# Low parts of the down-projection weights moved from the Pool engine to the Vector engine

A Trainium2 kernel in raw Bass, reviewed for correctness before it was run.

## The reference

~~~python
import math, functools
import jax, jax.numpy as jnp
from jax import lax
import numpy as np
D_MODEL = 1024
BATCH = 1
SEQ = 512
DEPTH = 1
DEC_BATCH = 1
DEC_SEQ = 64
PAST_LEN = 256
CHUNK = 64
QBLOCK = 128
HEAD_DIM = 64
A_HEADS = 8
A_KV_HEADS = 2
IDX_HEADS = 8
IDX_DIM = 64
B_HEADS = 4
TOPK_MAX = 256
D_FF = -(-8 * D_MODEL // (3 * 256)) * 256
ROPE_THETA = 10000.0
EPS = 1e-6
A_WIDTH = A_HEADS * HEAD_DIM
A_KV_WIDTH = A_KV_HEADS * HEAD_DIM
IDX_Q_WIDTH = IDX_HEADS * IDX_DIM
B_QK_WIDTH = B_HEADS * 2 * HEAD_DIM
B_V_WIDTH = B_HEADS * 2 * HEAD_DIM
IN_SPLITS = (A_WIDTH, A_KV_WIDTH, A_KV_WIDTH, IDX_Q_WIDTH, IDX_DIM, IDX_HEADS,
             B_QK_WIDTH, B_QK_WIDTH, B_V_WIDTH, D_MODEL, D_MODEL)
IN_COLS = sum(IN_SPLITS)
SPLIT_POINTS = tuple(sum(IN_SPLITS[:i + 1]) for i in range(len(IN_SPLITS) - 1))
IDX_SCALE = (IDX_HEADS * IDX_DIM) ** -0.5
ATTN_SCALE = HEAD_DIM ** -0.5
kernel_name = 'hybrid_dsa_diff_stream_encoder_step'
def rms_norm(x, g):
    xf = x.astype(jnp.float32)
    y = xf * lax.rsqrt(jnp.mean(xf * xf, axis=-1, keepdims=True) + EPS)
    return (y * g).astype(x.dtype)
def modulate(h, shift, scale):
    return h * (1 + scale[:, None]) + shift[:, None]
def rope(x, pos):
    half = x.shape[-1] // 2
    inv = 1.0 / (ROPE_THETA ** (jnp.arange(half, dtype=jnp.float32) / half))
    ang = pos.astype(jnp.float32)[:, None] * inv[None, :]
    shp = (ang.shape[0],) + (1,) * (x.ndim - 3) + (half,)
    cos = jnp.cos(ang).reshape(shp)
    sin = jnp.sin(ang).reshape(shp)
    x1 = x[..., :half].astype(jnp.float32)
    x2 = x[..., half:].astype(jnp.float32)
    out = jnp.concatenate([x1 * cos - x2 * sin, x2 * cos + x1 * sin], axis=-1)
    return out.astype(x.dtype)
def project(h, pos, w_in):
    bn, s, _ = h.shape
    z = h @ w_in
    qa, ka, va, qi, ki, wi, qb, kb, vb, ga, gb = jnp.split(z, SPLIT_POINTS, axis=-1)
    qa = rope(qa.reshape(bn, s, A_HEADS, HEAD_DIM), pos)
    ka = rope(ka.reshape(bn, s, A_KV_HEADS, HEAD_DIM), pos)
    va = va.reshape(bn, s, A_KV_HEADS, HEAD_DIM)
    qi = rope(qi.reshape(bn, s, IDX_HEADS, IDX_DIM), pos)
    ki = rope(ki, pos)
    qb = rope(qb.reshape(bn, s, B_HEADS, 2, HEAD_DIM), pos)
    kb = rope(kb.reshape(bn, s, B_HEADS, 2, HEAD_DIM), pos)
    vb = vb.reshape(bn, s, B_HEADS, 2 * HEAD_DIM)
    return qa, ka, va, qi, ki, wi, qb, kb, vb, ga, gb
def dsa_attend(qa, qi, wi, ka, va, ki, valid, topk):
    bn, q = qa.shape[:2]
    s = jnp.einsum('bqhd,bld->bqhl', qi, ki)
    score = jnp.einsum('bqhl,bqh->bql', jax.nn.relu(s), wi).astype(jnp.float32) * IDX_SCALE
    score = jnp.where(valid[None], score, -jnp.inf)
    top_s, top_i = lax.top_k(score, topk)
    sel_ok = jnp.isfinite(top_s)
    kg = jax.vmap(lambda kb_, ib: kb_[ib])(ka, top_i)
    vg = jax.vmap(lambda vb_, ib: vb_[ib])(va, top_i)
    qg = qa.reshape(bn, q, A_KV_HEADS, A_HEADS // A_KV_HEADS, HEAD_DIM)
    logits = jnp.einsum('bqkgd,bqjkd->bqkgj', qg, kg).astype(jnp.float32) * ATTN_SCALE
    logits = jnp.where(sel_ok[:, :, None, None, :], logits, -jnp.inf)
    p = jax.nn.softmax(logits, axis=-1)
    o = jnp.einsum('bqkgj,bqjkd->bqkgd', p.astype(vg.dtype), vg)
    return o.reshape(bn, q, A_WIDTH)
def diff_attend(qb, kb, vb, valid, lam, lam_init):
    bn, q = qb.shape[:2]
    logits = jnp.einsum('bqhcd,blhcd->bhcql', qb, kb).astype(jnp.float32) * ATTN_SCALE
    logits = jnp.where(valid[None, None, None], logits, -jnp.inf)
    p = jax.nn.softmax(logits, axis=-1)
    a = p[:, :, 0] - lam * p[:, :, 1]
    o = jnp.einsum('bhql,blhe->bqhe', a.astype(vb.dtype), vb).astype(jnp.float32)
    o = o * lax.rsqrt(jnp.mean(o * o, axis=-1, keepdims=True) + EPS) * (1.0 - lam_init)
    return o.astype(vb.dtype).reshape(bn, q, B_V_WIDTH)
def mix_prompt(qa, ka, va, qi, ki, wi, qb, kb, vb, lam, lam_init):
    bn, s = qa.shape[:2]
    nb = s // QBLOCK
    topk = min(TOPK_MAX, s // 4)
    k_chunk = jnp.arange(s) // CHUNK
    def blocks(t):
        return jnp.moveaxis(t.reshape((bn, nb, QBLOCK) + t.shape[2:]), 1, 0)
    def body(args):
        blk, qa_b, qi_b, wi_b, qb_b = args
        q_chunk = (blk * QBLOCK + jnp.arange(QBLOCK)) // CHUNK
        valid = k_chunk[None, :] <= q_chunk[:, None]
        oa = dsa_attend(qa_b, qi_b, wi_b, ka, va, ki, valid, topk)
        ob = diff_attend(qb_b, kb, vb, valid, lam, lam_init)
        return oa, ob
    oa, ob = lax.map(body, (jnp.arange(nb), blocks(qa), blocks(qi), blocks(wi), blocks(qb)))
    oa = jnp.moveaxis(oa, 0, 1).reshape(bn, s, A_WIDTH)
    ob = jnp.moveaxis(ob, 0, 1).reshape(bn, s, B_V_WIDTH)
    return oa, ob
def mix_sample(qa, ka, va, qi, ki, wi, qb, kb, vb, caches, lam, lam_init):
    c_ak, c_av, c_ik, c_bk, c_bv = caches
    ka_all = jnp.concatenate([c_ak, ka], axis=1)
    va_all = jnp.concatenate([c_av, va], axis=1)
    ki_all = jnp.concatenate([c_ik, ki], axis=1)
    kb_all = jnp.concatenate([c_bk, kb], axis=1)
    vb_all = jnp.concatenate([c_bv, vb], axis=1)
    q, l = qa.shape[1], ka_all.shape[1]
    valid = jnp.ones((q, l), dtype=bool)
    topk = min(TOPK_MAX, l // 4)
    oa = dsa_attend(qa, qi, wi, ka_all, va_all, ki_all, valid, topk)
    ob = diff_attend(qb, kb_all, vb_all, valid, lam, lam_init)
    return oa, ob
def run_layer(x, c, pos, mixer, w_ada, b_ada, g_pre_mix, g_post_mix, g_pre_ffn, g_post_ffn,
              w_in, w_o_a, w_o_b, w_out, w_gate, w_up, w_down):
    ada = jax.nn.silu(c) @ w_ada + b_ada
    sh1, sc1, gt1, sh2, sc2, gt2 = jnp.split(ada, 6, axis=-1)
    h = modulate(rms_norm(x, g_pre_mix), sh1, sc1)
    qa, ka, va, qi, ki, wi, qb, kb, vb, ga, gb = project(h, pos, w_in)
    oa, ob = mixer(qa, ka, va, qi, ki, wi, qb, kb, vb)
    m = jax.nn.sigmoid(ga) * (oa @ w_o_a) + jax.nn.sigmoid(gb) * (ob @ w_o_b)
    x = x + gt1[:, None] * rms_norm(m @ w_out, g_post_mix)
    h = modulate(rms_norm(x, g_pre_ffn), sh2, sc2)
    f = (jax.nn.silu(h @ w_gate) * (h @ w_up)) @ w_down
    x = x + gt2[:, None] * rms_norm(f, g_post_ffn)
    return x, (ka, va, ki, kb, vb)
def setup_inputs(seed: int = 0) -> dict:
    key = jax.random.key(seed)
    ks = jax.random.split(key, 32)
    D = D_MODEL
    def nrm(k, shape, scale):
        return jax.random.normal(k, shape, jnp.float32) * scale
    return {
        'x_prompt': nrm(ks[0], (BATCH, SEQ, D), 1.0),
        'x_sample': nrm(ks[1], (DEC_BATCH, DEC_SEQ, D), 1.0),
        'cache_a_k': nrm(ks[2], (DEPTH, DEC_BATCH, PAST_LEN, A_KV_HEADS, HEAD_DIM), 1.0),
        'cache_a_v': nrm(ks[3], (DEPTH, DEC_BATCH, PAST_LEN, A_KV_HEADS, HEAD_DIM), 1.0),
        'cache_idx_k': nrm(ks[4], (DEPTH, DEC_BATCH, PAST_LEN, IDX_DIM), 1.0),
        'cache_b_k': nrm(ks[5], (DEPTH, DEC_BATCH, PAST_LEN, B_HEADS, 2, HEAD_DIM), 1.0),
        'cache_b_v': nrm(ks[6], (DEPTH, DEC_BATCH, PAST_LEN, B_HEADS, 2 * HEAD_DIM), 1.0),
        'c_prompt': nrm(ks[7], (BATCH, D), 1.0),
        'c_sample': nrm(ks[8], (DEC_BATCH, D), 1.0),
        'w_ada': nrm(ks[9], (DEPTH, D, 6 * D), 0.5 * D ** -0.5),
        'b_ada': nrm(ks[10], (DEPTH, 6 * D), 0.02),
        'g_pre_mix': 1.0 + nrm(ks[11], (DEPTH, D), 0.05),
        'g_post_mix': 1.0 + nrm(ks[12], (DEPTH, D), 0.05),
        'g_pre_ffn': 1.0 + nrm(ks[13], (DEPTH, D), 0.05),
        'g_post_ffn': 1.0 + nrm(ks[14], (DEPTH, D), 0.05),
        'w_in': nrm(ks[15], (DEPTH, D, IN_COLS), D ** -0.5),
        'lam_q1': nrm(ks[16], (DEPTH, HEAD_DIM), 0.1),
        'lam_k1': nrm(ks[17], (DEPTH, HEAD_DIM), 0.1),
        'lam_q2': nrm(ks[18], (DEPTH, HEAD_DIM), 0.1),
        'lam_k2': nrm(ks[19], (DEPTH, HEAD_DIM), 0.1),
        'w_o_a': nrm(ks[20], (DEPTH, A_WIDTH, D), A_WIDTH ** -0.5),
        'w_o_b': nrm(ks[21], (DEPTH, B_V_WIDTH, D), B_V_WIDTH ** -0.5),
        'w_out': nrm(ks[22], (DEPTH, D, D), D ** -0.5),
        'w_gate': nrm(ks[23], (DEPTH, D, D_FF), D ** -0.5),
        'w_up': nrm(ks[24], (DEPTH, D, D_FF), D ** -0.5),
        'w_down': nrm(ks[25], (DEPTH, D_FF, D), D_FF ** -0.5),
    }
def reference(x_prompt, x_sample, cache_a_k, cache_a_v, cache_idx_k, cache_b_k, cache_b_v,
              c_prompt, c_sample, w_ada, b_ada, g_pre_mix, g_post_mix, g_pre_ffn, g_post_ffn,
              w_in, lam_q1, lam_k1, lam_q2, lam_k2, w_o_a, w_o_b, w_out, w_gate, w_up, w_down):
    pos_p = jnp.arange(x_prompt.shape[1])
    pos_s = cache_a_k.shape[2] + jnp.arange(x_sample.shape[1])
    yp, ys = x_prompt, x_sample
    rows_p, rows_s = [], []
    for l in range(DEPTH):
        lam_init = 0.8 - 0.6 * math.exp(-0.3 * l)
        lam = (jnp.exp(jnp.sum(lam_q1[l].astype(jnp.float32) * lam_k1[l].astype(jnp.float32)))
               - jnp.exp(jnp.sum(lam_q2[l].astype(jnp.float32) * lam_k2[l].astype(jnp.float32)))
               + lam_init)
        caches_l = (cache_a_k[l], cache_a_v[l], cache_idx_k[l], cache_b_k[l], cache_b_v[l])
        lw = (w_ada[l], b_ada[l], g_pre_mix[l], g_post_mix[l], g_pre_ffn[l], g_post_ffn[l],
              w_in[l], w_o_a[l], w_o_b[l], w_out[l], w_gate[l], w_up[l], w_down[l])
        prompt_mix = functools.partial(mix_prompt, lam=lam, lam_init=lam_init)
        sample_mix = functools.partial(mix_sample, caches=caches_l, lam=lam, lam_init=lam_init)
        yp, rp = run_layer(yp, c_prompt, pos_p, prompt_mix, *lw)
        ys, rs = run_layer(ys, c_sample, pos_s, sample_mix, *lw)
        rows_p.append(rp)
        rows_s.append(rs)
    def stack(rows, i):
        return jnp.stack([r[i] for r in rows], axis=0)
    return (yp, ys,
            stack(rows_p, 0), stack(rows_p, 1), stack(rows_p, 2), stack(rows_p, 3), stack(rows_p, 4),
            stack(rows_s, 0), stack(rows_s, 1), stack(rows_s, 2), stack(rows_s, 3), stack(rows_s, 4))
_drawn_inputs = setup_inputs
def setup_inputs(seed=0):
    import zlib
    import numpy as np
    out = dict(_drawn_inputs(seed))
    spreads = {}
    factors = {'g_post_mix': 3.707, 'g_pre_ffn': 2.902, 'g_post_ffn': 3.882}
    for name, (base, spread) in spreads.items():
        noise = np.random.default_rng([zlib.crc32(name.encode()), seed]).standard_normal(out[name].shape)
        drawn = base * np.exp(spread * noise) if base else spread * noise
        out[name] = __import__('jax').numpy.asarray(drawn.astype(out[name].dtype))
    for name, factor in factors.items():
        out[name] = (out[name] * factor).astype(out[name].dtype)
    return out
~~~

## The kernel before

This version passed the check below.

Parts that the change does not touch are left out, as marked.

~~~python
import math
from contextlib import ExitStack
import numpy as np
import concourse.bass as bass
from concourse import mybir
F32 = mybir.dt.float32
F32R = mybir.dt.float32r
ALU = mybir.AluOpType
ACT = mybir.ActivationFunctionType
AX = mybir.AxisListType
P = 128
D = 1024
KC = D // P
NS, NP_ = 64, 512
T = NS + NP_
HALF = T // 2
PAST = 256
KEYS = PAST + T
HD = 64
FF = 2816
FC = FF // P
AW, AKV, IQ, IH = 512, 128, 512, 8
BW = 512
TOPK_P, TOPK_S = min(256, NP_ // 4), min(256, (PAST + NS) // 4)
VW = AKV + BW
VWI = VW + IH
VH = VWI // 2
EPS = 1e-6
SCALE = HD ** -0.5
IDX_SCALE = (IH * HD) ** -0.5
LAM_INIT = 0.8 - 0.6 * math.exp(-0.3 * 0)
OUT_OF_REACH = -2e38
TAKEN = -3e38
FAR = 1e30
BLK_DOWN = FC // 2
KH = KC // 2
N_STD = 4
N_PAIR = FC - N_STD // 2
HX = HALF + 2
BY_VEC = (1, 3, 5)
QCOL = [0] + [NS + P * i for i in range(4)]
KCOL = [0] + [PAST + NS] * 4
NKEY = [PAST + NS, P, 2 * P, 3 * P, 4 * P]
NMOV = [max(n, 256) for n in NKEY]
NBLK = [-(-n // P) for n in NKEY]
VBLK = [0, 3, 3, 3, 3]
QUSE = [NS, P, P, P, P]
ROUNDS = [TOPK_S // 8, 0] + [TOPK_P // 8] * 3
MBOFF = [sum(NKEY[:i]) for i in range(5)]
NG = 8
NU = NG * 5
RING, RAW, RAW0 = 3, 3, 7
RAW_A = 6
RAW_V = 7
N_ADA0, N_ADA, QW = 16, 32, 256
ADA_SETS = [(0, 2, 8, 10), (4, 6, 12, 14)] + [tuple(8 * v + 2 * j for j in range(4)) for v in range(2, 6)]
GATES = [(name, d) for d in range(KC) for name in ("ga", "gb")]
FILL_B = [("qb", 1), *GATES[0:2], ("kb", 2), ("qb", 2), *GATES[2:4], ("kb", 3), ("qb", 3), *GATES[4:7],
          ("ka", 0), ("qa", 0), *GATES[7:9]]
FILL_A = [("qa", 1), GATES[9], ("qa", 2), GATES[10], ("qa", 3), *GATES[11:16]]
OT_ORDER = (4, 5, 6, 7, 0, 1, 2, 3)
OT_ACT = (4, 6)
N_FIRST = 2
# ... lines 64 to 69 left out
PRODUCTS = (("A11", "B11"), ("S2", "T2"), ("A12", "B21"), ("S1", "T1"), ("S3", "T3"), ("A22", "T4"), ("S4", "B22"))
POOL_LO = (3, 4, 5)
HI_FIRST = (0, 3, 4, 5, 1, 2, 6)
SUMS = ("S1", "S2", "S3", "S4")
N_PROD = len(PRODUCTS)
T_ORDER = ("T2", "T1", "T3", "T4")
T_MADE = ("T1", "T3", "T2", "T4")
CH = plan()
C_OUT = len(CH)
C_GU = C_OUT + KC
C_DN = C_GU + 2 * FC
AT = {c: i for i, c in enumerate(CH)}
ROPES = [c for c in CH if c[0] in ("ki", "qi", "kb", "qb", "ka", "qa")]
ROPE_AT = {c: i for i, c in enumerate(ROPES)}
KTILES = [c for c in ROPES if c[0][0] == "k"]
KT_AT = {c: i for i, c in enumerate(KTILES)}
N_KI = ROPE_AT[("qi", 3)] + 1
N_VEC = ROPE_AT[("qb", 0)] + 1
# ... lines 88 to 187 left out
def build(nc, a, o):
    with ExitStack() as ctx:
# ... lines 190 to 332 left out
        SLOT, TB, FT = 512 * 4, KH * HX * 4, T * 4
# ... lines 334 to 372 left out
        FH_AFTER = [places[t // 2][1] for t in range(FC)]
        BD = BLK_DOWN * P * 4
        rawd, n = sb("rawd", [P, 2, BLK_DOWN * P], F32, off_sraw)
        dhi0, n = sb("dhi0", [P, BLK_DOWN * P], F32R, n)
        assert n <= off_k0 + SLOT
# ... lines 378 to 381 left out
        assert n <= off_t2 + TB
        dhi, dlo = [dhi0, dhi1], [dlo0, dlo1]
        off_y = [raw_off, raw_off + 2 * FT, off_b[1] + TB, off_b[3] + TB]
        ymix = [sb(f"ymix{i}", [P, 2, T], F32, off_y[i])[0] for i in range(KC // 2)]
        sq2 = [sb(f"sq2_{i}", [P, T], F32, at_)[0] for i, at_ in enumerate((own_hi_at(A0), off_k0_lo + SLOT, off_k3))]
        g_raw = nc.dram_tensor("g_raw", (KC, P, 2, T), F32, kind="Internal").ap()
        def pb(name, shape):
            return ctx.enter_context(nc.psum_tensor(name, shape, F32))
# ... lines 390 to 394 left out
        def sem(name):
            return ctx.enter_context(nc.semaphore(name))
# ... lines 397 to 401 left out
        x_in = [sem(f"x_in{i}") for i in range(2)]
        down_in = [sem(f"down_in{i}") for i in range(2)]
        cache_in = [sem(f"cache_in{i}") for i in range(len(KTILES))]
        k_out = [sem(f"k_out{i}") for i in range(len(KTILES))]
# ... lines 406 to 452 left out
        d_lo_vec = sem("d_lo_vec")
        d_hi, d_lo = sem("d_hi"), sem("d_lo")
        first_full, first_out, sg_ready = sem("first_full"), sem("first_out"), sem("sg_ready")
        SCHED = schedule()
# ... lines 457 to 473 left out
        T_OUT = len(takers)
        takers += ["A"] * KC
        T_GU = len(takers)
        takers += ["D"] * N_STD
        T_DN = len(takers)
# ... lines 479 to 489 left out
        SPANS = ((1, 0, NS), (0, NS, T))
        HALF_SPANS = (((1, 0, NS), (0, NS, HALF)), ((0, HALF, T),))
        COLS = (slice(0, HALF), slice(HALF, T))
        S_BANK = (pvb[:, 0:HALF], lg[:, 0, 0:HALF])
# ... lines 494 to 523 left out
        def wait_down_lo(eng, d, k):
            if d:
                eng.wait_ge(d_lo, 2 * (d - 1) + k + 1)
            else:
                eng.wait_ge(d_lo_vec, k + 1)
# ... lines 529 to 615 left out
        def _(sp):
# ... lines 617 to 704 left out
            for d in range(KC):
                for k in range(2):
# ... lines 707 to 710 left out
                    else:
                        sp.wait_ge(d_lo, 2 * (d - 2) + k + 1)
                    sp.dma_start(rawd[:, k, :], a["w_d"][2 * d + k]).then_inc(down_in[k], 16)
            for h in range(2):
                for i in range(KC // 2):
# ... lines 716 to 725 left out
        def _(act):
# ... lines 727 to 1039 left out
            t_split(3)
            def silu(i):
                act.wait_ge(gt_ready, i + 1)
                for w, c0, c1 in SPANS:
                    ins = act.activation(gt[:, c0:c1], gt[:, c0:c1], ACT.Silu, bias=gbuf[:, 2, HALF + w:HALF + w + 1])
                ins.then_inc(sg_ready, 1)
            def copy_p1(i):
                act.wait_ge(st_full, made(i, 0))
                if i:
                    act.wait_ge(c21_c22, i)
                act.activation(vbuf[:, 1, :], tb[:, 0:HX], ACT.Copy).then_inc(p1_out, 1)
            def hi_down(d, k):
                act.wait_ge(down_in[k], 16 * (d + 1))
                if d:
                    wait_down(act, d - 1, k)
                else:
                    wait_pair_lo(act, N_PAIR - 1)
                    act.wait_ge(st_full, made(N_PAIR - 1, k))
                act.activation(dhi[k][:, :], rawd[:, k, :], ACT.Copy).then_inc(d_hi, 1)
            def f_whole(t0, t1):
                for t in range(t0, t1):
                    act.wait_ge(f_ready, t + 1)
                    act.wait_ge(st_full, made(N_PAIR - 1, FH_AFTER[t]))
                    act.activation(fh[t][:, :], fx[t][:, :], ACT.Copy).then_inc(f_hi, 1)
            for i in range(N_PAIR):
                if i:
                    operand_hi(i, N_PROD - 1)
                copy_p1(i)
                if i + 1 < N_PAIR:
                    operand_hi(i + 1, 0)
                if i:
                    silu(i - 1)
                if i + 1 < N_PAIR:
                    for k in range(1, N_PROD - 1):
                        operand_hi(i + 1, k)
            f_whole(0, 1)
            hi_down(0, 0)
            f_whole(1, 6)
            hi_down(0, 1)
            f_whole(6, 10)
            silu(N_PAIR - 1)
            f_whole(10, FC)
            act.activation(scratch[:, 0:1], eps[:, 0:1], ACT.Sqrt)
            act.wait_ge(gg_ready, 4)
            for d in range(KC - 1):
                hi_down(d + 1, 0)
                hi_down(d + 1, 1)
                f_tile(T_DN + d, d)
            for h in range(2):
                last_tile(T_DN + KC - 1, KC - 1, h)
        @block.gpsimd
        def _(pool):
            pool.memset(cf[:, :, :], 0.0).then_inc(consts, 1)
            pool.memset(ones[:, :], 1.0).then_inc(consts, 1)
            pool.memset(eps[:, :], EPS).then_inc(consts, 1)
            def lo(c):
                wait_raw(pool, c)
                pool.wait_ge(w_hi, c + 1)
                if c == C_GU + 1:
                    pool.wait_ge(g_out[0], 16 * KC)
                else:
                    slot_free(pool, c)
                whole, rest = parts_of(c)
                pool.tensor_tensor(rest, raw_of(c), whole.bitcast(F32), ALU.subtract).then_inc(w_lo, 1)
            for c in range(3):
                lo(c)
            pool.wait_ge(trig_in, 32)
            for s in SCHED:
                if s[0] == "end":
                    c = s[1]
                    if CH[c] not in ROPE_AT:
                        lo(c + RING)
                    else:
                        r = ROPE_AT[CH[c]]
                        if r >= N_VEC:
                            turns_of(pool, c, r)
                        lo(c + RING)
                elif s[0] == "v" and s[1] == 1:
                    pool.wait_ge(pj_act, taken(tile_of[("v", 1)], "A"))
                    pool.dma_start(o["v_p"], vt[:, 3:7, 0:VW]).then_inc(vp_out, 16)
            for d in range(KC):
                pool.wait_ge(m_hi, d + 1)
                if d == KC // 2:
                    pool.wait_ge(g_out[1], 16 * KC)
                pool.tensor_tensor(ml[:, d, :], mt[:, :], mh[:, d, :].bitcast(F32), ALU.subtract).then_inc(m_lo, 1)
                lo(AT[("wo", d)] + RING)
            pool.memset(acc1[:, :], 0.0).then_inc(acc_zero, 1)
            pool.wait_ge(m_lo, KC)
            pool.memset(hf1[0][:, :, HALF:HX], 0.0).then_inc(pads, 1)
            pool.wait_ge(acc_zero, 1)
            def squares(n, d, acc, sq):
                pool.wait_ge(ysq_ready, n * (KC + 2) + d + 1)
                if d:
                    pool.wait_ge(acc_ready, (N_SUM0 if n else KC - 1) + d)
                pool.tensor_tensor(acc[:, :], acc[:, :], sq, ALU.add).then_inc(acc_ready, 1)
            def y_tile(d):
                if d < KC - 2:
                    squares(0, d, acc1, sq1[:, d, :])
            for d in range(KC):
                if d < KC - 1:
                    lo(C_OUT + d + RING)
                y_tile(d)
            lo(C_OUT + KC - 1 + RING)
            lo(C_GU + N_STD - 1)
            for i in range(N_PAIR):
                if i:
                    pool.wait_ge(st_full, made(i - 1, 5))
                for k in POOL_LO:
                    src = operand(pool, i, k)
                    pool.wait_ge(st_hi, whole(i, k))
                    operand_free(pool, i, k)
                    pool.tensor_tensor(op_lo[k][:, :], src, op_hi[k][:, :].bitcast(F32), ALU.subtract).then_inc(st_lo, 1)
                if i == 0:
                    pool.memset(acc2[:, :], 0.0).then_inc(acc_zero, 1)
                    pool.wait_ge(acc_zero, 2)
            def lo_down(d, k):
                pool.wait_ge(down_in[k], 16 * (d + 1))
                pool.wait_ge(d_hi, 2 * d + k + 1)
                wait_down(pool, d - 1, k)
                pool.tensor_tensor(dlo[k][:, :], rawd[:, k, :], dhi[k][:, :].bitcast(F32), ALU.subtract)\
                    .then_inc(d_lo, 1)
            for d in range(KC - 1):
                lo_down(d + 1, 0)
                lo_down(d + 1, 1)
                squares(1, d, acc2, sq2[d % 3][:, :])
        @block.vector
        def _(v):
            chain = [0]
            def link(ins):
                chain[0] += 1
                ins.then_inc(dve, 1)
                v.wait_ge(dve, chain[0])
            v.wait_ge(consts, 3)
            def ada_columns(n):
                v.wait_ge(ada_cols, n + 1)
                got = tb[:, 0:QW].rearrange("p (b j c) -> p j b c", b=2, j=4)
                runs = [(0, 4)] if n >= 2 else [(0, 2), (2, 4)]
                for j0, j1 in runs:
                    g, m = ADA_SETS[n][j0], 2 * (j1 - j0)
                    ins = v.tensor_tensor(ada[:, g:g + m, :].rearrange("p (j b) c -> p j b c", b=2), got[:, j0:j1, :, 0:2],
                                          bada[:, g:g + m, :].rearrange("p (j b) c -> p j b c", b=2), ALU.add)
                ins.then_inc(ada_done, 1)
            def scale0(half):
                v.wait_ge(ada_done, half + 1)
                k0, k1 = 4 * half, 4 * half + 4
                for w in range(2):
                    v.scalar_tensor_tensor(out=gs[:, 0, k0:k1, w], in0=ada[:, KC + k0:KC + k1, w], scalar=1.0,
                                           in1=gains[:, 0, k0:k1], op0=ALU.add, op1=ALU.mult).then_inc(gs_ready, 1)
            def normalise(kc):
                v.tensor_tensor(xt[:, kc, :], xt[:, kc, :], rstd0[:, :], ALU.mult).then_inc(xn_ready, 1)
            v.wait_ge(sq_ready, 2)
            v.tensor_tensor(acc0[:, :], sq0[:, 0, :], sq0[:, 1, :], ALU.add).then_inc(acc_ready, 1)
            for kc in range(2, KC):
                v.wait_ge(sq_ready, kc + 1)
                v.wait_ge(acc_ready, kc - 1)
                v.tensor_tensor(acc0[:, :], acc0[:, :], sq0[:, kc, :], ALU.add).then_inc(acc_ready, 1)
            v.wait_ge(misc_in, 16 * 5)
            link(v.tensor_tensor(lamv[:, 0:2, :], lamv[:, 0:2, :], lamv[:, 2:4, :], ALU.mult))
            v.tensor_reduce(lam[:, 0:2], lamv[:, 0:2, :], AX.X, ALU.add).then_inc(lam_dots, 1)
            v.wait_ge(pj_act, taken(tile_of["stat0"], "A"))
            v.reciprocal(rstd0[:, :], rms0[:, :]).then_inc(rstd_ready, 1)
            v.wait_ge(rstd_ready, 1)
            for kc in range(2):
                normalise(kc)
            ada_columns(0)
            scale0(0)
            def gain_scale(n, sc):
                for w in range(2):
                    v.scalar_tensor_tensor(out=gs[:, n, :, w], in0=ada[:, sc:sc + KC, w], scalar=1.0,
                                           in1=gains[:, 2 * n, :], op0=ALU.add, op1=ALU.mult).then_inc(mod_ready, 1)
            def modulated_lo(n, hf, hi_, lo_, kc):
                v.wait_ge(h_hi, n * KC + kc + 1)
                v.tensor_tensor(lo_[:, kc, :], hf, hi_[:, kc, :].bitcast(F32), ALU.subtract).then_inc(h_lo, 1)
            def lo_h0(kc):
                modulated_lo(0, hf0[:, kc % 3, :], hh, hl, kc)
            def modulate0(kc):
                v.wait_ge(gs_ready, 2 * (kc // 4 + 1))
                v.wait_ge(xn_ready, kc + 1)
                if kc >= 3:
                    v.wait_ge(h_lo, kc - 2)
                for w, c0, c1 in SPANS:
                    ins = v.tensor_scalar(hf0[:, kc % 3, c0:c1], xt[:, kc, c0:c1], gs[:, 0, kc, w:w + 1], ada[:, kc, w:w + 1],
                                          ALU.mult, ALU.add)
                ins.then_inc(hf_ready, 1)
            for half in range(2):
                if half:
                    ada_columns(1)
                    scale0(1)
                modulate0(4 * half + 1)
                lo_h0(4 * half)
                if not half:
                    normalise(2)
                    normalise(3)
                modulate0(4 * half + 3)
                for kc in range(1, 4):
                    lo_h0(4 * half + kc)
                    if not half:
                        normalise(kc + 3)
                if not half:
                    normalise(KC - 1)
            def v_lo(k):
                v.wait_ge(rawv_in[k % RAW_V], 16 * (k // RAW_V + 1))
                v.wait_ge(wv_hi, k + 1)
                v.tensor_tensor(wv_l[:, k, :], rawv[:, k % RAW_V, :], wv_h[:, k, :].bitcast(F32), ALU.subtract)\
                 .then_inc(wv_lo, 1)
            v.wait_ge(lam_exp, 1)
            link(v.tensor_tensor(lam[:, 2:3], lam[:, 0:1], lam[:, 1:2], ALU.subtract))
            link(v.tensor_scalar(lam[:, 2:3], lam[:, 2:3], -1.0, -LAM_INIT, ALU.mult, ALU.add))
            for k in range(4):
                v_lo(k)
            v.wait_ge(trig_in, 32)
            def rope(c):
                r = ROPE_AT[CH[c]]
                turns_of(v, c, r)
            def rope_lo_part(c):
                name = CH[c]
                r = ROPE_AT[name]
                v.wait_ge(rope_hi, r + 1)
                if name in KT_AT:
                    dst = kz_of(name)
                    for m in range(2):
                        ins = v.scalar_tensor_tensor(out=dst[:, 1, m, :], in0=ro[:, r % 2, :], scalar=hmask[:, m:m + 1],
                                                     in1=dst[:, 0, m, :].bitcast(F32), op0=ALU.mult, op1=ALU.subtract)
                    ins.then_inc(rope_lo, 1)
                else:
                    qh, ql = q_of(name)
                    v.scalar_tensor_tensor(out=ql, in0=ro[:, r % 2, PAST:KEYS], scalar=q_scale(name), in1=qh.bitcast(F32),
                                           op0=ALU.mult, op1=ALU.subtract).then_inc(rope_lo, 1)
            def take_out(j):
                tile = tile_of[("otr", j)]
                v.wait_ge(pj_full, full(tile))
                v.tensor_copy(oT[:, j, NS:T], pj[tile % 2][:, 0, :])
                v.tensor_copy(oT[:, j, 0:NS], pj[tile % 2][:, 1, 0:NS]).then_inc(pj_dve, 1)
            ix = 0
            for s in SCHED:
                if s[0] == "end":
                    if ROPE_AT.get(CH[s[1]], N_VEC) < N_VEC:
                        rope(s[1])
                elif s[0] == "vsplit":
# ... lines 1279 to 1289 left out
                elif s[0] == "osplit":
                    for i in range(s[1], s[2]):
                        kc = OT_ORDER[i]
                        v.wait_ge(ot_hi, i + 1)
                        v.tensor_tensor(otl[:, kc, :], oT[:, kc, :], oth[:, kc, :].bitcast(F32), ALU.subtract).then_inc(ot_lo, 1)
                elif s[0] == "v":
                    t = s[1]
# ... lines 1297 to 1424 left out
            def weight_sum(i, j):
                a11, a12, a21, a22 = (sraw_of(i, m, k) for m in range(2) for k in range(2))
                x, y, op = ((a21, a22, ALU.add), (ssum[:, 0, :], a11, ALU.subtract), (a11, a21, ALU.subtract),
                            (a12, ssum[:, 1, :], ALU.subtract))[j]
                if j == 0:
                    wait_sraw(v, i, 1)
# ... lines 1431 to 1487 left out
                if h == 0:
                    v.wait_ge(first_full, 1)
                    v.tensor_tensor(sg[:, COLS[0]], g[:, 0, 0:HALF], rstd2[:, COLS[0]], ALU.mult).then_inc(first_out, 1)
                    v.tensor_tensor(ft[:, COLS[0]], u[:, 0, 0:HALF], rstd2[:, COLS[0]], ALU.mult).then_inc(first_out, 1)
                else:
                    v.wait_ge(pj_full, full(T_GU + 1))
                    v.tensor_tensor(sg[:, COLS[1]], g[:, 1, 0:HALF], rstd2[:, COLS[1]], ALU.mult)
                    v.tensor_copy(shift_g[:, :], g[:, 1, HALF:HALF + 2]).then_inc(pj_dve, 1)
                    v.tensor_tensor(ft[:, COLS[1]], u[:, 1, 0:HALF], rstd2[:, COLS[1]], ALU.mult)
                    v.tensor_copy(shift_u[:, :], u[:, 1, HALF:HALF + 2]).then_inc(pj_dve, 1)
            def t_make(k):
                b11, b21 = hf1[0][:, 0:KH, :], hf1[0][:, KH:KC, :]
                b12, b22 = hf1[1][:, 0:KH, :], hf1[1][:, KH:KC, :]
                x, y = ((b12, b11), (b22, b12), (b22, b11), (b21, b22))[k]
                if k == 0:
                    v.wait_ge(h_hi, 3 * KC)
                    v.wait_ge(pads, 1)
                elif k == 2:
                    v.wait_ge(t_ready, 1)
                elif k == 3:
                    v.wait_ge(t_ready, 3)
                v.tensor_tensor(t_f[T_MADE[k]], x, y, ALU.subtract).then_inc(t_ready, 1)
            def t_rest(k):
                name = T_ORDER[k]
                v.wait_ge(t_hi, k + 1)
                v.tensor_tensor(t_l[name][:, :, :], t_f[name], t_h[name][:, :, :].bitcast(F32), ALU.subtract).then_inc(t_lo, 1)
            def f_made(t, gate_, up_):
                v.wait_ge(sg_ready, t + 1)
                if t < 2:
                    parts = [(fx[t][:, c0:c1], up_[:, c0:c1], gate_[:, c0:c1], shift_u[:, w:w + 1]) for w, c0, c1 in SPANS]
                else:
                    parts = [(fx[t][:, 0:NS], up_[:, 0, 0:NS], gate_[:, 0:NS], up_[:, 1, HALF + 1:HX]),
                             (fx[t][:, NS:HALF], up_[:, 0, NS:HALF], gate_[:, NS:HALF], up_[:, 1, HALF:HALF + 1]),
                             (fx[t][:, HALF:T], up_[:, 1, 0:HALF], gate_[:, HALF:T], up_[:, 1, HALF:HALF + 1])]
                for to, x, y, shift in parts:
                    ins = v.scalar_tensor_tensor(out=to, in0=x, scalar=shift, in1=y, op0=ALU.add, op1=ALU.mult)
                ins.then_inc(f_ready, 1)
            def operand_rest(i, k):
                src = operand(v, i, k)
                v.wait_ge(st_hi, whole(i, k))
                operand_free(v, i, k)
                v.tensor_tensor(op_lo[k][:, :], src, op_hi[k][:, :].bitcast(F32), ALU.subtract).then_inc(vec_lo, 1)
            inverse(rstd2, 1, 0)
            first_half(0)
            t_make(0)
            inverse(rstd2, 1, 1)
            first_half(1)
            t_make(1)
            t_make(2)
            weight_sum(0, 3)
            v.wait_ge(pj_dve, taken(T_GU + 1, "D"))
            f_made(0, sg, ft)
            operand_rest(0, 0)
            t_rest(0)
            n = T_GU + 2
            v.wait_ge(pj_full, full(n))
            v.wait_ge(f_ready, 1)
            v.tensor_tensor(two(sg[:, :]), pj_view(n), two(rstd2[:, :]), ALU.mult)
            v.tensor_copy(shift_g[:, :], pj[n % 2][:, 1, HALF:HX]).then_inc(pj_dve, 1)
            operand_rest(0, 1)
            operand_rest(0, 2)
            t_rest(1)
            v.wait_ge(pj_full, full(n + 1))
            v.tensor_tensor(two(ft[:, :]), pj_view(n + 1), two(rstd2[:, :]), ALU.mult)
            v.tensor_copy(shift_u[:, :], pj[(n + 1) % 2][:, 1, HALF:HX]).then_inc(pj_dve, 1)
            t_make(3)
            t_rest(2)
            t_rest(3)
            operand_rest(0, N_PROD - 1)
            v.wait_ge(pj_dve, taken(T_GU + 3, "D"))
            f_made(1, sg, ft)
            weight_sum(1, 0)
            weight_sum(1, 1)
            v.wait_ge(f_ready, 2)
            def rest_of_f(t0, t1):
                for t in range(t0, t1):
                    v.wait_ge(f_hi, t + 1)
                    v.tensor_tensor(fl[t][:, :], fx[t][:, :], fh[t][:, :].bitcast(F32), ALU.subtract).then_inc(f_lo, 1)
            def combine(i):
                p1 = vbuf[:, 1, :].unsqueeze(1).to_broadcast([P, 2, HX])
                u3 = p1
                u2 = gbuf[:, 0, :].unsqueeze(1).to_broadcast([P, 2, HX])
                v.wait_ge(p1_out, i + 1)
                v.wait_ge(st_full, made(i, 2))
                v.tensor_tensor(gbuf[:, 0:2, :], p1, lg[:, :, 0:HX], ALU.add).then_inc(u2_c11, 1)
                v.wait_ge(st_full, made(i, 4))
                v.wait_ge(u2_c11, i + 1)
                v.tensor_tensor(vbuf[:, :, :], u2, pj4[:, 1:3, 0:HX], ALU.add).then_inc(u4_u3, 1)
                v.wait_ge(st_full, made(i, 5))
                v.wait_ge(u4_u3, i + 1)
                if i:
                    v.wait_ge(f_ready, i + 2)
                v.tensor_tensor(up[:, :, :], u3, pj4[:, 0:2, 0:HX], ALU.add).then_inc(c21_c22, 1)
                v.wait_ge(st_full, made(i, 6))
                v.wait_ge(sg_ready, i + 2)
                v.tensor_tensor(gbuf[:, 2, :], vbuf[:, 0, :], pvb[:, 0:HX], ALU.add).then_inc(c12_out, 1)
                v.wait_ge(c12_out, i + 1)
                v.tensor_tensor(two(gt[:, :]), gbuf[:, 1:3, 0:HALF], two(rstd2[:, :]), ALU.mult).then_inc(gt_ready, 1)
                v.wait_ge(c21_c22, i + 1)
                v.tensor_tensor(up[:, :, 0:HALF], up[:, :, 0:HALF], two(rstd2[:, :]), ALU.mult).then_inc(up_ready, 1)
            for i in range(N_PAIR):
                more = i + 1 < N_PAIR
                if i:
                    combine(i - 1)
                    operand_rest(i, N_PROD - 1)
                if more and i:
                    weight_sum(i + 1, 0)
                    weight_sum(i + 1, 1)
                if more:
                    operand_rest(i + 1, 0)
                if i:
                    v.wait_ge(up_ready, i)
                    f_made(i + 1, gt, up)
                if more:
                    operand_rest(i + 1, 1)
                    weight_sum(i + 1, 2)
                    weight_sum(i + 1, 3)
                    operand_rest(i + 1, 2)
            def down_rest(k):
                v.wait_ge(d_hi, k + 1)
                v.wait_ge(st_full, made(N_PAIR - 1, 2 if k == 0 else 1))
                v.tensor_tensor(dlo[k][:, :], rawd[:, k, :], dhi[k][:, :].bitcast(F32), ALU.subtract).then_inc(d_lo_vec, 1)
            rest_of_f(0, 1)
            down_rest(0)
            rest_of_f(1, 6)
            combine(N_PAIR - 1)
            rest_of_f(6, 8)
            down_rest(1)
            rest_of_f(8, 14)
            v.wait_ge(up_ready, N_PAIR)
            f_made(FC - 1, gt, up)
            rest_of_f(14, FC)
            v.wait_ge(pj_act, taken(T_DN + KC - 2, "A"))
            for h in range(2):
                c0, c1 = h * HALF, (h + 1) * HALF
                v.wait_ge(rms3_ready, h + 1)
                v.reciprocal(rstd3[:, c0:c1], rms3[:, c0:c1]).then_inc(rstd_ready, 1)
                v.wait_ge(rstd_ready, 6 + h)
                v.wait_ge(last_out, h + 1)
                r2 = rstd3[:, c0:c1].unsqueeze(1).to_broadcast([P, 2, HALF])
                pairs = KC // 2
                for i in range(pairs + 1):
                    if i < pairs:
                        y2 = ymix[i][:, :, c0:c1]
                        v.tensor_tensor(y2, y2, r2, ALU.mult).then_inc(yr3_ready, 1)
                    if i:
                        y2, x2 = ymix[i - 1][:, :, c0:c1], x1[:, 2 * i - 2:2 * i, c0:c1]
                        v.wait_ge(yr3_ready, pairs * h + i)
                        v.tensor_tensor(x2, y2, x2, ALU.add).then_inc(x2_ready, 1)
        @block.tensor
        def _(pe):
            mm = pe.matmul
            def ada_chunk(k):
                n, kc = divmod(k, KC)
                if k < N_ADA0:
                    pe.wait_ge(raw0_in[k % RAW0], 16 * (k // RAW0 + 1))
                    w = raw0[:, k % RAW0, :]
                else:
                    i = k - N_ADA0
                    pe.wait_ge(rawa_in[i % RAW_A], 16 * (i // RAW_A + 1))
                    w = rawa[i % RAW_A][:, :]
                if k == N_ADA0:
                    pe.wait_ge(e_ready, NU)
                    pe.wait_ge(pt_ready, sets)
                if kc == 0 and n >= 2:
                    pe.wait_ge(ada_sb, n - 1)
                for j in range(4):
                    ins = mm(lg[32 * j:32 * j + 32, n % 2, 0:QW], cf[:, kc, :], w[:, j * QW:(j + 1) * QW], start=(kc == 0),
                             stop=(kc == KC - 1))
                ins.then_inc(ada_used, 1)
            def ada_rows(n):
                pe.wait_ge(ada_sb, n + 1)
                if n:
                    pe.wait_ge(ada_done, n)
                for k in range(QW // P):
                    ins = pe.transpose(tb[:, k * P:(k + 1) * P], row[:, k * P:(k + 1) * P], ident[:, :])
                ins.then_inc(ada_cols, 1)
            def stat(tile, blocks_, waits):
                pj_free(pe, tile)
                for i, x in enumerate(blocks_):
                    pe.wait_ge(*waits[i])
                    for h in range(2):
                        ins = mm(pj[tile % 2][:, h, 0:HALF], ones[:, :], x[:, h * HALF:(h + 1) * HALF], start=(i == 0),
                                 stop=(i == len(blocks_) - 1))
                ins.then_inc(pj_full, 1)
            def blocks(c, tile, kcs, xh, xl, first, last):
                for kc in kcs:
                    b = kc * P
                    for w, x in ((whi, xh), (whi, xl), (wlo, xh)):
                        for h in range(2):
                            ins = mm(pj[tile % 2][:, h, 0:HALF], w[:, slot(c), b:b + P], x[:, kc, h * HALF:(h + 1) * HALF],
                                     start=(kc == first and w is whi and x is xh),
                                     stop=(kc == last and w is wlo))
                return ins
            def half_blocks(c, tile, kc, xh, xl, h, n=HALF):
                b = kc * P
                whole, rest = parts_of(c)
                for i, (w, x) in enumerate(((whole, xh), (whole, xl), (rest, xh))):
                    ins = mm(pj[tile % 2][:, h, 0:n], w[:, b:b + P], x, start=(kc == 0 and i == 0),
                             stop=(kc == KC - 1 and i == 2))
                return ins
            def first_parts(kc, tiles=range(N_FIRST)):
                pe.wait_ge(h_lo, kc + 1)
                for c in tiles:
                    if kc == 0:
                        wait_lo(pe, c)
                        pj_free(pe, tile_of[c])
                    ins = blocks(c, tile_of[c], [kc], hh, hl, 0, KC - 1)
                    if kc == KC - 1:
                        ins.then_inc(pj_full, 1)
            pe.wait_ge(consts, 2)
            pe.wait_ge(c_silu, 1)
            for k in range(KC):
                ada_chunk(k)
                if k == 2:
                    stat(tile_of["stat0"], [acc0], [(acc_ready, KC - 1)])
            pe.wait_ge(misc_in, 16 * 5)
            ada_rows(0)
            for k in range(KC, N_ADA0):
                ada_chunk(k)
                if k == KC + 3:
                    first_parts(0)
                if k == N_ADA0 - 2:
                    first_parts(1)
            ada_rows(1)
            for kc in range(2, KC - 3):
                first_parts(kc)
            for c in range(N_FIRST):
                for kc in range(KC - 3, KC):
                    first_parts(kc, (c,))
            def outputs(src, dst):
# ... lines 1719 to 1918 left out
            def down_block(tile, k, b, h):
                kc = BLK_DOWN * k + b
                for w, x in ((dhi, fh), (dhi, fl), (dlo, fh)):
                    ins = mm(pj[tile % 2][:, h, 0:HALF], w[k][:, b * P:(b + 1) * P], x[kc][:, h * HALF:(h + 1) * HALF],
                             start=(kc == 0 and w is dhi and x is fh), stop=(kc == FC - 1 and w is dlo))
                return ins
            def stat3(h):
# ... lines 1926 to 1931 left out
            for d in range(KC - 1):
# ... lines 1933 to 1937 left out
                for k in range(2):
                    wait_down_lo(pe, d, k)
                    for b in range(BLK_DOWN):
                        kc = BLK_DOWN * k + b
                        if d == 0:
                            pe.wait_ge(f_lo, kc + 1)
                        for w, x in ((dhi, fh), (dhi, fl), (dlo, fh)):
                            for h in range(2):
                                ins = mm(bank_of(tile)[:, h, 0:HALF], w[k][:, b * P:(b + 1) * P],
                                         x[kc][:, h * HALF:(h + 1) * HALF],
                                         start=(kc == 0 and w is dhi and x is fh), stop=(kc == FC - 1 and w is dlo))
                    ins.then_inc(pj_full if k else down_used, 1)
            tile = T_DN + KC - 1
# ... lines 1951 to 1971 left out
C_QA, C_KA, C_VA, C_QI = 0, AW, AW + AKV, AW + 2 * AKV
C_KI = C_QI + IQ
C_WI = C_KI + HD
C_QB = C_WI + IH
C_KB, C_VB = C_QB + BW, C_QB + 2 * BW
C_GA = C_VB + BW
C_GB = C_GA + D
IN_CHUNKS = ([(("ki", 0), pair(C_KI, C_KI))]
# ... lines 1980 to 1984 left out
W_ROW = {name: i for i, (name, _) in enumerate(IN_CHUNKS)}
S_WO = len(IN_CHUNKS)
W_ROW.update({("wo", d): S_WO + d for d in range(KC)})
S_OUT = S_WO + KC
def kernel(**inputs):
# ... lines 1990 to 2025 left out
    arrays = {
# ... lines 2027 to 2033 left out
        "cos": _np.tile(cos, (4, 1)), "sin": _np.concatenate([-sin, -sin, sin, sin], axis=0),
# ... lines 2035 to 2039 left out
    a = {k: nc.dram_tensor("in_" + k, v.shape, _mybir.dt.from_np(v.dtype), kind="ExternalInput").ap()
         for k, v in arrays.items()}
    outs = {"yT": (KC, P, T), "kT": (len(KTILES), P, T), "v_p": (P, 4, VW), "v_s": (NS, VW)}
    o = {k: nc.dram_tensor("out_" + k, s, F32, kind="ExternalOutput").ap() for k, s in outs.items()}
# ... lines 2044 to 2059 left out
~~~

## The change

The fp32 product is built from a rounded high part and a low part of each weight. For down-projection tiles 1 to 7 the low part `rawd - dhi` was computed on Pool; the change computes it on Vector, which is faster at two-input elementwise work. The same waits (`down_in`, `d_hi`, `wait_down`) and the same `d_lo` increments are kept, so the SP loads and the PE need no change. Pool keeps only the running sum of squares in that phase.

~~~diff
--- before.py
+++ after.py
@@ -1151,17 +1151,9 @@
                     pool.tensor_tensor(op_lo[k][:, :], src, op_hi[k][:, :].bitcast(F32), ALU.subtract).then_inc(st_lo, 1)
                 if i == 0:
                     pool.memset(acc2[:, :], 0.0).then_inc(acc_zero, 1)
                     pool.wait_ge(acc_zero, 2)
-            def lo_down(d, k):
-                pool.wait_ge(down_in[k], 16 * (d + 1))
-                pool.wait_ge(d_hi, 2 * d + k + 1)
-                wait_down(pool, d - 1, k)
-                pool.tensor_tensor(dlo[k][:, :], rawd[:, k, :], dhi[k][:, :].bitcast(F32), ALU.subtract)\
-                    .then_inc(d_lo, 1)
             for d in range(KC - 1):
-                lo_down(d + 1, 0)
-                lo_down(d + 1, 1)
                 squares(1, d, acc2, sq2[d % 3][:, :])
         @block.vector
         def _(v):
             chain = [0]
@@ -1599,8 +1591,17 @@
                     v.wait_ge(up_ready, i)
                     f_made(i + 1, gt, up)
                 if more:
                     operand_rest(i + 1, 1)
+            def lo_down(d, k):
+                v.wait_ge(down_in[k], 16 * (d + 1))
+                v.wait_ge(d_hi, 2 * d + k + 1)
+                wait_down(v, d - 1, k)
+                v.tensor_tensor(dlo[k][:, :], rawd[:, k, :], dhi[k][:, :].bitcast(F32), ALU.subtract)\
+                    .then_inc(d_lo, 1)
+            for d in range(1, KC):
+                for k in range(2):
+                    lo_down(d, k)
                     weight_sum(i + 1, 2)
                     weight_sum(i + 1, 3)
                     operand_rest(i + 1, 2)
             def down_rest(k):
~~~

## The check

The check is the build for the chip, then a run in the instruction-level simulator with its race detector on. The run must end, and the outputs must be finite and agree with the reference within bounds. The ways it can end:

A. it passes
B. a data race: two accesses to the same memory (SBUF, PSUM or DRAM) that nothing orders, a PSUM bank conflict among them
C. a semaphore race: a wait that different increments can meet, or an increment or clear that is not ordered with a wait and can change what the wait sees
D. deadlock or hang: instructions wait on each other for ever, whether the build finds the cycle, the simulator stops, or the run times out
E. NaN or inf turns up in an output or on the way
F. wrong values: finite, but they differ from the reference by more than the check allows
G. a read of memory that was never written or still holds another tile's data, or an access out of bounds
H. the build refuses the kernel: no space, an operand or instruction that the hardware rules do not allow, or a check of the builder such as low-precision accumulation
I. the chip stops the program with an error

## The review, before the run

**What the edited text parses to.** The new `def lo_down` stands at the indentation of `for i in range(N_PAIR)`, so it ends that loop's body early. The three lines that closed the body, `weight_sum(i + 1, 2)`, `weight_sum(i + 1, 3)` and `operand_rest(i + 1, 2)`, are indented 20 columns. That is the body depth of the new `for k in range(2)`, so Python accepts them there. They are no longer under `if more:`. They now run 14 times after the pair loop, with `i = 19`, hence for pair 20. Pairs run 0 to 19 (`N_PAIR = 22 - 2 = 20`).

**Pair 1, engine by engine.**
- Before the loop, Vector makes sums 0 and 1 of pair 1 (`weight_sum(1, 0)`, `weight_sum(1, 1)`). Trip `i = 0` used to make S3 and S4 and the low part of A12. Now it does only `operand_rest(1, 0)` and `operand_rest(1, 1)`.
- ACT, in its trip `i = 0`, runs `copy_p1(0)`, `operand_hi(1, 0)`, then `operand_hi(1, k)` for k = 1 to 5. k = 4 is product ("S3", "T3"). S3 of pair 1 is `weight_sum(1, 2)`, which is never issued. ACT therefore stops there, assuming `operand_hi` waits for its sum as the working version must.
- Vector, in trip `i = 1`, gets through `combine(0)`: `p1_out` is 1 and pair 0's products are complete. It then enters `operand_rest(1, N_PROD - 1)`, which waits `st_hi >= whole(1, 6)`. ACT issues `operand_hi(1, 6)` only in its next trip, behind the blocked one. Its source S4 was never made either.
- Pool blocks in `POOL_LO` at k = 4 of pair 1 for the same reason. PE lacks `op_lo[2]` of pair 1 because `operand_rest(1, 2)` is gone.

ACT waits for Vector and Vector waits for ACT. No other engine makes the weight sums. Vector's queue is in order, so nothing later in its program can help. The Trainium skill's "Debugging Trainium Hangs" lists an unsatisfiable set of semaphore waits as a cause of a kernel hang.

**Second, independent cycle: the position of `lo_down`.** Suppose the three lines were back in the loop.
- `lo_down(1, 0)` waits `d_hi >= 3`. That comes from ACT's `hi_down(1, 0)`, which stands behind `silu(N_PAIR - 1)` and `f_whole(10, FC)`.
- `silu(19)` needs `gt_ready >= 20`, so `combine(19)`. `f_whole` needs `f_ready >= 22`, so `f_made(FC - 1)`. `f_ready` holds 21 at that point.
- `combine(N_PAIR - 1)`, `f_made(FC - 1)`, `down_rest` and `rest_of_f` all come after the new loop on Vector.
- `hi_down(1, 0)` also calls `wait_down(act, 0, 0)`, which needs PE to finish part 0 of tile 0. PE waits `d_lo_vec` and `f_lo`, both later on Vector.

The move needed the tail of Vector's program, after `rest_of_f(14, FC)`.

**Checked and sound in itself.**
- `d_lo` still has 14 increments, in order (1,0), (1,1), …, (7,1). This matches `2 * (d - 1) + k + 1` in `wait_down_lo` and SP's `2 * (d - 2) + k + 1`.
- Shapes, dtypes and the `bitcast(F32)` of the subtraction are unchanged.
- Pool's `squares(1, d, ...)` has its own `ysq_ready` and `acc_ready` waits.

**Other ways to fail first.**
- The calls for pair 20 are traced at build. If `sraw_of`, `whole` or `made` indexes a table by pair, Python stops there. The visible uses look arithmetic or modular, so this is a small chance.
- A removed wait might expose a race before the stall, but `combine(0)` names its own `p1_out`, `st_full`, `u2_c11` and `u4_u3` waits.
- Wrong values would need the run to end, and it cannot.

**Least trusted place:** the new `for d … for k` block on Vector and the three lines it takes in.

A 1%, B 2%, C 1%, D 90%, E 0%, F 1%, G 1%, H 4%, I 0%.

Forecast: D

## The result

The version deadlocked.

~~~text
DeadlockException: Deadlock detected!
simulate(): machine quiescent with 5 timeline(s) still parked — deadlock:
  core 0 I-10165: parked on SemWait { wait: SyncWait { sync_type: semaphore, id: 242, ant_name: Some("vec_lo"), wait_mode: sem_ge_imm, wait_value: Some(7), wait_reg: None }, receive_overhead_ns: 12 }
  core 0 I-1920: parked on SemWait { wait: SyncWait { sync_type: semaphore, id: 227, ant_name: Some("s_ready"), wait_mode: sem_ge_imm, wait_value: Some(7), wait_reg: None }, receive_overhead_ns: 4 }
  core 0 I-2979: parked on SemWait { wait: SyncWait { sync_type: semaphore, id: 227, ant_name: Some("s_ready"), wait_mode: sem_ge_imm, wait_value: Some(7), wait_reg: None }, receive_overhead_ns: 8 }
  core 0 I-4613: parked on SemWait { wait: SyncWait { sync_type: semaphore, id: 227, ant_name: Some("s_ready"), wait_mode: sem_ge_imm, wait_value: Some(8), wait_reg: None }, receive_overhead_ns: 11 }
  core 0 I-540: parked on SemWait { wait: SyncWait { sync_type: semaphore, id: 229, ant_name: Some("st_lo"), wait_mode: sem_ge_imm, wait_value: Some(6), wait_reg: None }, receive_overhead_ns: 0 }
  Core 0: DVE waits for an instruction of its own.
  Core 0: DVE is stuck at I-4613 (EventSemaphore, just before kernel.py:1521): s_ready (Sem227) is 6 and must be >= 8. DVE I-4617 (TensorTensor, kernel.py:1430) would add 1, but comes 3 instructions after this wait, on the same engine; 63 more instructions would add to it.
  Core 0: ACT is stuck at I-1920 (EventSemaphore, just before kernel.py:1009): s_ready (Sem227) is 6 and must be >= 7. DVE I-4617 (TensorTensor, kernel.py:1430) would add 1, but comes 3 instructions after I-4613, where DVE is stuck; 63 more instructions would add to it.
  Core 0: SP is stuck at I-540 (EventSemaphore, just before kernel.py:703): st_lo (Sem229) is 4 and must be >= 6. PL I-2980 (TensorTensor, kernel.py:1151) would add 1, but comes 1 instruction after I-2979, where PL is stuck; 55 more instructions would add to it.
  Core 0: PE is stuck at I-10165 (EventSemaphore, just before kernel.py:1913): vec_lo (Sem242) is 6 and must be >= 7. DVE I-4614 (TensorTensor, kernel.py:1521) would add 1, but comes 1 instruction after I-4613, where DVE is stuck; 68 more instructions would add to it.
  Core 0: PL is stuck at I-2979 (EventSemaphore, just before kernel.py:1151): s_ready (Sem227) is 6 and must be >= 7. DVE I-4617 (TensorTensor, kernel.py:1430) would add 1, but comes 3 instructions after I-4613, where DVE is stuck; 63 more instructions would add to it.
~~~

## The repair

A later version passed the same check. Against the failing version:

~~~diff
--- before.py
+++ after.py
@@ -1586,44 +1586,44 @@
                     weight_sum(i + 1, 0)
                     weight_sum(i + 1, 1)
                 if more:
                     operand_rest(i + 1, 0)
                 if i:
                     v.wait_ge(up_ready, i)
                     f_made(i + 1, gt, up)
                 if more:
                     operand_rest(i + 1, 1)
-            def lo_down(d, k):
-                v.wait_ge(down_in[k], 16 * (d + 1))
-                v.wait_ge(d_hi, 2 * d + k + 1)
-                wait_down(v, d - 1, k)
-                v.tensor_tensor(dlo[k][:, :], rawd[:, k, :], dhi[k][:, :].bitcast(F32), ALU.subtract)\
-                    .then_inc(d_lo, 1)
-            for d in range(1, KC):
-                for k in range(2):
-                    lo_down(d, k)
                     weight_sum(i + 1, 2)
                     weight_sum(i + 1, 3)
                     operand_rest(i + 1, 2)
             def down_rest(k):
                 v.wait_ge(d_hi, k + 1)
                 v.wait_ge(st_full, made(N_PAIR - 1, 2 if k == 0 else 1))
                 v.tensor_tensor(dlo[k][:, :], rawd[:, k, :], dhi[k][:, :].bitcast(F32), ALU.subtract).then_inc(d_lo_vec, 1)
             rest_of_f(0, 1)
             down_rest(0)
             rest_of_f(1, 6)
             combine(N_PAIR - 1)
             rest_of_f(6, 8)
             down_rest(1)
             rest_of_f(8, 14)
             v.wait_ge(up_ready, N_PAIR)
             f_made(FC - 1, gt, up)
             rest_of_f(14, FC)
+            def lo_down(d, k):
+                v.wait_ge(down_in[k], 16 * (d + 1))
+                v.wait_ge(d_hi, 2 * d + k + 1)
+                wait_down(v, d - 1, k)
+                v.tensor_tensor(dlo[k][:, :], rawd[:, k, :], dhi[k][:, :].bitcast(F32), ALU.subtract)\
+                    .then_inc(d_lo, 1)
+            for d in range(1, KC):
+                for k in range(2):
+                    lo_down(d, k)
             v.wait_ge(pj_act, taken(T_DN + KC - 2, "A"))
             for h in range(2):
                 c0, c1 = h * HALF, (h + 1) * HALF
                 v.wait_ge(rms3_ready, h + 1)
                 v.reciprocal(rstd3[:, c0:c1], rms3[:, c0:c1]).then_inc(rstd_ready, 1)
                 v.wait_ge(rstd_ready, 6 + h)
                 v.wait_ge(last_out, h + 1)
                 r2 = rstd3[:, c0:c1].unsqueeze(1).to_broadcast([P, 2, HALF])
                 pairs = KC // 2
~~~

## Which parts matter

Each of these was run through the same check:

- only the part of the repair at lines 1595 to 1603 (from `def lo_down(d, k):`) of the failing version: deadlocked, as before
- only the part of the repair at lines 1621 to 1621 (from `v.wait_ge(pj_act, taken(T_DN + KC - 2, "A"))`) of the failing version: deadlocked, as before

## Why

**The fault.** The block from `def lo_down(d, k):` to `lo_down(d, k)` was pasted into the middle of Vector's `for i in range(N_PAIR):` body. The `def` sits at the loop's own indentation, so it ends the loop. The three lines below it, `weight_sum(i + 1, 2)`, `weight_sum(i + 1, 3)` and `operand_rest(i + 1, 2)`, become part of the body of the new `for k in range(2):`. Inside the pair loop nobody makes S3 and S4 of pairs 1 to 19 any more.

**The arithmetic of the message.** Before the stall Vector issues four sums for pair 0 and sums 0 and 1 of pair 1, so `s_ready` is 6. `vec_lo` has six increments: `operand_rest(0, k)` for k = 0, 1, 2, 6, then `operand_rest(1, 0)` and `operand_rest(1, 1)` in trip `i = 0`.

The counts of later increments confirm the parse. Trips 1 to 18 still issue 36 sums, and the new loop issues 2 in each of its 14 trips, which is 28. The total of 64 is I-4617 and "63 more". For `vec_lo`, 19 calls with k = 6, 36 with k = 0 or 1, and 14 in the new loop make 69, which is I-4614 and "68 more".

**Order of the stall.**
- Vector, in trip `i = 1`, passes `combine(0)` and reaches `operand_rest(1, N_PROD - 1)`, whose source is S4 of pair 1. It needs `s_ready` >= 8 and has 6. The next increment is I-4617, `weight_sum(2, 0)`, 3 instructions later in the same queue. The tool says "DVE waits for an instruction of its own."
- ACT needs `s_ready` >= 7, which is S3 of pair 1, as trip `i = 0` reaches `operand_hi(1, 4)`.
- Pool needs the same value for k = 4 of pair 1. Its `st_lo` is 4: three for pair 0, and k = 3 of pair 1.
- PE needs `vec_lo` >= 7. Vector's seventh increment is the instruction it cannot reach.
- SP needs `st_lo` >= 6, which Pool cannot give.

So Vector alone is stuck, and the other four hang from it directly or through Pool.

**The repair.** It does two things, and the part runs show that neither suffices alone.
- Removing the block at lines 1595 to 1603 puts the three lines back under `if more:`. With this alone the run still deadlocked. Its message is not printed. By the code, nothing shown then increments `d_lo`, while PE's `wait_down_lo` for d = 1 needs `d_lo` >= 1 and SP needs it from d = 2.
- Inserting the block before `v.wait_ge(pj_act, taken(T_DN + KC - 2, "A"))` supplies the 14 `d_lo` increments after `rest_of_f(14, FC)`. With this alone the misplaced copy remains, so the stall at pair 1 remains. This run also deadlocked.

Together they cure the fault: each sum again precedes its users, and `lo_down` follows the Vector work that ACT and PE need before `hi_down(1, 0)` can run. Neither of the two parts could be left out; the single lines within them were not tried.

**Not settled.** The three lines back in the pair loop, with `lo_down` still ahead of `rest_of_f(0, 1)`, was not run. By code order it should stall too. `lo_down(1, 0)` needs `d_hi` >= 3, which ACT gives only after `f_whole(10, FC)`, and that needs `f_made(FC - 1, gt, up)`, later on Vector.

## On a chip

The chip would hang as well: Vector's wait on `s_ready` can be met only by an instruction behind it in its own queue, which the Trainium skill's "TensorE: Matmul & The Clock Gate" calls strict FIFO. This rests on that page and on the code order and the tool's message; no chip run is shown.

## The review in hindsight

The review was right, and for the right reason. The deciding step was reading the indentation: the `def` ends the pair loop and the three following lines move into the new `for k` body. It then found ACT and Pool blocked on S3 of pair 1, Vector blocked in `operand_rest(1, N_PROD - 1)`, and PE short of the low part of A12. The tool shows all four.

One detail is off. The review has Vector wait on `st_hi >= whole(1, 6)` and concludes that "ACT waits for Vector and Vector waits for ACT". The tool parks Vector on `s_ready` >= 8, so Vector waits for its own later instruction and no cycle between engines is needed. In `operand_rest` the call `src = operand(v, i, k)` stands before the `st_hi` wait. The review already noted that S4 was never made, but the body of `operand` is left out, so this could not be read off with certainty.

Its second cycle, from the position of `lo_down`, follows from code order, but no run isolates it.

## What to carry to other kernels

When a block is moved in Python kernel code, re-read the indentation of the lines just below the insertion: a `def` at loop level ends the loop, and deeper lines after it may silently join a new loop. Count the increments that each trip still makes and compare them with the waits; here `s_ready` stood at 6 against waits of 7 and 8. When work moves to another engine, place it after everything on that engine which its waits depend on. Removing it from the wrong place without issuing it elsewhere also deadlocked.
